# A change to a kernel

A Trainium2 kernel in raw Bass. Each change is traced through the code before it is run; then its result is given, and at the end why.

## The inputs

From the reference program:

~~~python
D_MODEL = 1024
BATCH = 1
SEQ = 256
DEPTH = 2
HEAD_DIM = 64
A_WIDTH = D_MODEL // 2
A_HEADS = A_WIDTH // HEAD_DIM
CHUNK = 128
B_WIDTH = D_MODEL // 2
CONV_WIDTH = 31
IN_WIDTH = 2 * A_WIDTH + 2 * B_WIDTH
ATTN_HEADS = D_MODEL // HEAD_DIM
DILATED_PATTERNS = ((128, 1), (512, 4), (2048, 16))
BLOCK = 128
ROPE_THETA = 10000.0
D_FF = 2816
FFN_CONV_WIDTH = 3
EPS = 1e-6
NEG = -1e30
DEPTH_2 = 1
N_BRANCH = 3
BRANCH_WIDTH = 512
SSM_HEADS = 8
SSM_HEAD_DIM = 64
SSM_INNER = 512
SSM_GROUPS = 2
SSM_STATE = 128
SSM_CONV = 4
SSD_CHUNK = 128
SSM_XBC = SSM_INNER + 2 * SSM_GROUPS * SSM_STATE
SB_HEADS = 4
SB_HEAD_DIM = 128
SB_INNER = 512
SB_BLOCK = 128
GDN_HEADS = 4
GDN_HEAD_DIM = 128
GDN_INNER = 512
GDN_CONV = 4
GDN_CHUNK = 64
MOE_GROUPS = 4
EXPERTS_PER_GROUP = 8
N_EXPERTS = 32
MOE_TOP_K = 2
EXPERT_FF = 512
MOE_BLOCK = 128
IN_SPLITS = (SSM_INNER, SSM_XBC, SSM_HEADS, 3 * SB_INNER, 3 * GDN_INNER, GDN_HEADS, GDN_HEADS, GDN_INNER, N_BRANCH * D_MODEL)
def setup_inputs(seed=0):
    out = dict(first_inputs(seed))
    for name, value in second_inputs(seed + 1).items():
        if name != "x":
            out[name + "_2"] = value
    return out
def setup_inputs(seed=0):
    import zlib
    import numpy as np
    out = dict(_drawn_inputs(seed))
    spreads = {}
    factors = {'even_b_in': 2.859,
     'even_v_ln_g': 6.631,
     'even_v_ln_b': 7.511,
     'even_b_s': 4.526,
     'even_conv_ln_g': 4.176,
     'even_conv_ln_b': 5.17,
     'odd_norm_g': 6.122,
     'ffn_norm_g': 2.906,
     'ffn_conv_b': 2.672,
     'norm_mix_2': 7.35,
     'norm_ffn_2': 6.083,
     'ssm_conv_b_2': 32.589,
     'ssm_d_2': 64.0,
     'ssm_norm_2': 29.573,
     'sb_q_norm_2': 8.0,
     'sb_k_norm_2': 8.0,
     'gdn_norm_2': 8.0,
     'b_group_2': 64.0,
     'b_router_2': 8.0}
    for name, (base, spread) in spreads.items():
        noise = np.random.default_rng([zlib.crc32(name.encode()), seed]).standard_normal(out[name].shape)
        drawn = base * np.exp(spread * noise) if base else spread * noise
        out[name] = jnp.asarray(drawn.astype(out[name].dtype))
    for name, factor in factors.items():
        out[name] = (out[name] * factor).astype(out[name].dtype)
    return out
~~~

## The kernel

This version passes the check below. Parts that the changes do not touch are left out, as marked.

~~~python
from contextlib import ExitStack
import numpy as np
import concourse.bass as bass
from concourse import mybir
F32 = mybir.dt.float32
F32R = mybir.dt.float32r
I32 = mybir.dt.int32
ALU = mybir.AluOpType
ACT = mybir.ActivationFunctionType
AX = mybir.AxisListType.X
ds = bass.ds
P = 128
T = 256
NT = T // P
D = 1024
KD = D // P
HALF = 512
KH = HALF // P
CONV = 31
FF = 2816
KF = FF // P
HEADS = 16
HD = 64
EPS = 1e-6
NEG = -1e30
RING = 4
ADA = 24
ARING = 3
E = 32
EG = 4
SLOTS = 64
PASSES = T // SLOTS
NE = E * PASSES
Z0, XBC0, DT0, SB0, GQ0, GAB0, GG0, BR0 = 0, 512, 1536, 1544, 3080, 4616, 4624, 5136
LN_PANELS = 16
OUT0 = LN_PANELS
QKV1 = OUT0 + KD + 3 * KF
OUT1 = QKV1 + 3 * KD
BLOCK2 = OUT1 + KD + 3 * KF
PANELS = BLOCK2 + 40 + 36 + KD
def is_split(n):
# ... lines 42 to 52 stand in the diff
             ("ffn_cb", 2 * 44), ("final_norm", 8), ("c", 8), ("b_ada", 48), ("norm_mix", 8), ("norm_ffn", 8),
             ("ssm_cw", 32), ("ssm_cb", 8), ("ssm_norm", 4), ("ssm_d", 4), ("sb_qn", 1), ("sb_kn", 1),
             ("gdn_cw", 48), ("gdn_norm", 1)]
    at, out = 0, {}
    for name, n in sizes:
        out[name] = (at, n)
        at += n
    return out, at
def const_arrays():
    j = np.arange(P)[:, None]
    t = np.arange(P)[None, :]
    same = (j // 64) == (t // 64)
    d = np.arange(P) % HD
    inv = (10000.0 ** (-np.arange(HD // 2, dtype=np.float32) / np.float32(HD // 2))).astype(np.float32)
    ang = (np.arange(T, dtype=np.float32)[None, :] * inv[d % 32][:, None]).astype(np.float32)
    swap = np.zeros((P, P), np.float32)
    for p in range(P):
        if p % HD < 32:
            swap[p + 32, p] = -1.0
        else:
            swap[p - 32, p] = 1.0
    def pattern_bias(q0, k0):
        q = q0 + np.arange(P)[:, None]
        k = k0 + np.arange(P)[None, :]
        n = np.zeros((P, P))
        for dil in (1, 4, 16):
            n += (k <= q) & ((q - k) % dil == 0) & ((q - k) // dil <= P)
        return np.where(n > 0, np.log(np.maximum(n, 1)), NEG)
    out = {
        "eps": np.full((P, 1), EPS), "one": np.ones((P, 1)), "ones": np.ones((P, P)),
# ... lines 83 to 104 left out
    def __call__(self, sem, k=1):
# ... lines 106 to 116 left out
def program(nc, A, out):
# ... lines 118 to 120 left out
    with ctx:
        def sb(name, shape, dt=F32):
            return ctx.enter_context(nc.sbuf_tensor(name, shape, dt))
        def sem(name):
            return ctx.enter_context(nc.semaphore(name))
# ... lines 126 to 130 left out
        ring = sb("ring", [P, RING, D])
        colp = sb("colp", [P, ncols])
        nconst = sum(v.shape[1] for v in consts.values())
# ... lines 134 to 136 left out
        gains = sb("gains", [P, 2 * KD])
        modrow = sb("modrow", [P, 512])
        c_act = sb("c_act", [P, KD])
        ARENA = 33008
        K, at = {}, 0
        for name, v in consts.items():
            K[name] = cst[:, at:at + v.shape[1]]
            at += v.shape[1]
        def col(name, i=0, n=1):
            a = cols[name][0] + i
            return colp[:, a:a + n]
        with ExitStack() as first_block:
            def sb1(name, shape, dt=F32, stack=first_block):
                return stack.enter_context(nc.sbuf_tensor(name, shape, dt))
            aring = sb1("aring", [P, ARING, 2 * D])
            w_hi, w_lo = sb1("w_hi", [P, RING, D], F32R), sb1("w_lo", [P, RING, D], F32R)
            r_hi, r_lo = sb1("r_hi", [P, KD, T], F32R), sb1("r_lo", [P, KD, T], F32R)
            with ExitStack() as mixers:
                MIXERS = 14528
                mixers_t = sb1("mixers", [P, MIXERS], stack=mixers)
            hid_hi, hid_lo = sb1("hid_hi", [P, KF, T], F32R), sb1("hid_lo", [P, KF, T], F32R)
            ub = sb1("ub", [P, 4, T])
            sgf = sb1("sgf", [P, 2, T])
        arena_t = sb("arena", [P, ARENA])
        lin = [ctx.enter_context(nc.psum_tensor(f"lin{b}", [P, 512], F32)) for b in range(4)]
        stat = ctx.enter_context(nc.psum_tensor("stat", [P, 4, T], F32))
        mixp = ctx.enter_context(nc.psum_tensor("mixp", [P, 4, T], F32))
        consts_loaded = sem("consts_loaded")
        extra_loaded = sem("extra_loaded")
        panel_loaded = [sem(f"panel_loaded{b}") for b in range(RING)]
# ... lines 167 to 173 stand in the diff
        sums_ready = sem("sums_ready")
        ln_done = sem("ln_done")
        rs_ready = sem("rs_ready")
        mean_ready = sem("mean_ready")
        centred = sem("centred")
        h_ready = sem("h_ready")
        dve_step = sem("dve_step")
        act_step = sem("act_step")
# ... lines 182 to 187 stand in the diff
        vt_ready = sem("vt_ready")
        vt_copied = sem("vt_copied")
        mixed_ready = sem("mixed_ready")
        ya_ready = sem("ya_ready")
        yb_normed = sem("yb_normed")
        yb_ready = sem("yb_ready")
        rot_ready = sem("rot_ready")
        qk_ready = sem("qk_ready")
        vt1_ready = sem("vt1_ready")
        vt1_copied = sem("vt1_copied")
        scores_ready = sem("scores_ready")
        scores_read = sem("scores_read")
        max_ready = sem("max_ready")
        exp_ready = sem("exp_ready")
        probs_ready = sem("probs_ready")
        pt_ready = sem("pt_ready")
        pt_copied = sem("pt_copied")
        o_ready = sem("o_ready")
        o_copied = sem("o_copied")
        ada_loaded = [sem(f"ada_loaded{b}") for b in range(ARING)]
        ada_done = sem("ada_done")
        modrow_ready = sem("modrow_ready")
        mod_turned = sem("mod_turned")
        mod_read = sem("mod_read")
        stored = sem("stored")
        events = {}
        def ev(name):
            if name not in events:
                events[name] = sem(name)
            return events[name]
# ... lines 218 to 233 left out
        beta, beta_in, eg, beg, kdec = (buf(NT, 4) for _ in range(5))
# ... lines 235 to 238 left out
        g_kt, g_vt, g_er, g_kb, g_qd, g_dec, g_mt, g_at, g_d, g_dt, g_w, g_ml, g_r2 = (buf(4, T) for _ in range(13))
# ... lines 240 to 258 left out
        e_hg, e_hgT_flat, e_sg, e_hid, e_yb = buf(512, of=a), buf(512, of=a), buf(T, of=a), buf(T, of=a), buf(512, of=a)
        e_hgT = e_hgT_flat.rearrange("p (j h s) -> p j h s", j=4, h=2)
        e_dT = buf(512, of=a)
        e_hidT = e_dT[:, 0:T].rearrange("p (j h s) -> p j h s", j=2, h=2)
        rankp, wp = buf(NT, NE + 2, of=a), buf(NT, NE + 2, of=a)
        r_lg, r_ml, r_oh1, r_oh2, assign, r_rank = (buf(NT, n, of=a) for n in (36, E, E, E, E, E))
        r_goh, r_ge = buf(NT, EG, of=a), buf(NT, EG, of=a)
        r_best, r_at, r_m1, r_m2, r_e2, r_pg, r_w1, r_w2 = (buf(NT, of=a) for _ in range(8))
        r_cnt = buf(1, of=a)
        flag_i = ctx.enter_context(nc.sbuf_tensor("flag_i", [P, 1], I32))[:, :]
        M = {n: sem(f"moe_{n}") for n in ("gu_loaded0", "gu_loaded1", "d_loaded0", "d_loaded1", "sel", "selw", "hg", "hgT",
                                          "silu", "hid", "dT", "yb", "A", "B", "C", "D", "E", "F", "y", "flag")}
        class Panels:
            def __init__(self, eng):
                self.eng, self.n, self.free = eng, 0, [0] * 4
            def done(self, j=0, it=None, per=RING):
                self.eng.wait_ge(panel_done, self.n + j + 1 if it is None else it * per + (self.n + j + 1))
                return (self.n + j) % RING
            def taken(self, j, it=None, per=1):
                b = (self.n + j) % RING
                v = self.free[b] + j // RING + 1
                self.eng.wait_ge(bank_free[b], v if it is None else it * per + v)
            def advance(self, k):
                for _ in range(k):
                    self.free[self.n % RING] += 1
                    self.n += 1
            def advance_down(self):
                self.n += KF
                self.free = [f + 1 for f in self.free]
            def settled(self):
# ... lines 289 to 297 stand in the diff
        v0 = a.take(KH * T).rearrange("p (k t) -> p k t", k=KH)
        sg0 = a.take(KH * T).rearrange("p (k t) -> p k t", k=KH)
        hc0 = a.take(KH * (T + PADC)).rearrange("p (k t) -> p k t", k=KH)
        cv0 = a.take(KH * T).rearrange("p (k t) -> p k t", k=KH)
        xc0 = a.take(KH * T).rearrange("p (k t) -> p k t", k=KH)
        vt0 = a.take(NT * HALF).rearrange("p (c f) -> p c f", c=NT)
        ws0 = a.take(8 * P).rearrange("p (h t) -> p h t", h=8)
        wsm0 = a.take(8 * P).rearrange("p (h t) -> p h t", h=8)
        bs0 = a.take(4 * P).rearrange("p (j t) -> p j t", j=4)
        a = Arena(mixers_t, MIXERS)
        qk1 = a.take(16 * T).rearrange("p (k t) -> p k t", k=16)
        qs1 = a.take(2 * T).rearrange("p (k t) -> p k t", k=2)
        rc1 = a.take(2 * T).rearrange("p (k t) -> p k t", k=2)
        v1 = a.take(8 * T).rearrange("p (k t) -> p k t", k=8)
        vt1 = a.take(NT * D).rearrange("p (c f) -> p c f", c=NT)
        SC = 3 * P
        s1 = a.take(4 * SC).rearrange("p (b s) -> p b s", b=4)
        p1 = a.take(4 * SC).rearrange("p (b s) -> p b s", b=4)
        pt1 = a.take(4 * SC).rearrange("p (b s) -> p b s", b=4)
        mx1 = a.take(2 * HEADS)
        l1 = a.take(2 * HEADS)
        r1 = a.take(2 * HEADS)
        block = ctx.enter_context(nc.Block())
        def statbank(n):
            return stat[:, 2 * (n % 2):2 * (n % 2) + 2, :].rearrange("p a t -> p (a t)")
        def mixbank(n):
            return mixp[:, 2 * (n % 2):2 * (n % 2) + 2, :].rearrange("p a t -> p (a t)")
        def downbank(n):
            return statbank(n) if n < 2 else mixbank(n)
        @block.sync
        def _(sp):
# ... lines 329 to 331 left out
            def load_panel(j=None, it=None, per=RING):
                n = n_panels[0] + (j or 0)
                slot = n % RING
                if n >= RING and is_split(n - RING):
                    wait_split(sp, n - RING, it)
                elif it is not None:
# ... lines 338 to 340 left out
                if it is None:
                    src = A["panels"][n, :, :]
                else:
                    src = A["panels"][ds(it * per + n, 1), :, :].rearrange("o p k -> p (o k)")
                sp.dma_start(ring[:, slot, :], src).then_inc(panel_loaded[slot], 16)
                if it is None:
                    n_panels[0] += 1
            def load_panels(count):
                for _ in range(count):
                    load_panel()
            def load_loop(count):
                with sp.Fori(0, count // RING) as it:
# ... lines 353 to 372 left out
            for _ in range(4):
# ... lines 374 to 381 left out
            def load_ffn(ada=0):
                load_panels(4)
                load_ada(ada)
                load_loop(2 * KF - 4)
# ... lines 386 to 395 left out
            load_panels(PANELS - BLOCK2)
            panels_seen.advance(LN_PANELS + KD + 2 * KF)
            panels_seen.advance_down()
            panels_seen.advance(3 * KD)
            panels_seen.advance(KD + 2 * KF)
            panels_seen.advance_down()
            panels_seen.advance(PANELS - BLOCK2)
            panels_seen.settled()
            def load_expert(e, s, before=None):
                if before is not None:
# ... lines 406 to 409 left out
                if before is not None:
# ... lines 411 to 415 left out
            with sp.Fori(1, E // 2) as it:
                for s in range(2):
                    load_expert(ds(it * 2 + s, 1), s, it * 2 + (s - 1))
            sp.wait_ge(M["flag"], 1)
            more = sp.value_load(flag_i[0:1, 0:1], min_val=0, max_val=1)
            with sp.If(more == 1):
                for p in range(1, PASSES):
                    with sp.Fori(0, E // 2) as it:
                        for s in range(2):
                            load_expert(ds(it * 2 + s, 1), s, it * 2 + (s - 1 + p * E))
# ... lines 426 to 429 left out
        @block.tensor
        def _(pe):
            seen = Seen()
            panels = Panels(pe)
            def panel(j=0, it=None, per=RING):
                n = panels.n + j
                v = 16 * (n // RING + 1)
                pe.wait_ge(panel_loaded[n % RING], v if it is None else it * (16 * per // RING) + v)
                return n % RING
            def bank(b, it=None, per=1, later=0):
                v = panels.free[b] + later
                if it is not None:
# ... lines 442 to 448 left out
            def split_matmul(o, w, r, start, stop):
                slot, c = w
                pe.matmul(o, w_hi[:, slot, c], r[0], start=start, stop=False, skip_group_check=True)
                pe.matmul(o, w_hi[:, slot, c], r[1], start=False, stop=False, skip_group_check=True)
                return pe.matmul(o, w_lo[:, slot, c], r[0], start=False, stop=stop, skip_group_check=True)
            def split_linear(b, first=False):
                for i in range(KD):
                    if first:
# ... lines 457 to 460 left out
            def product(b, rhs, k=KD, first=False):
                w = ring[:, b, 0:k * P].rearrange("p (k n) -> p k n", k=k)
                for i in range(k):
                    if first:
# ... lines 465 to 467 left out
            def linear(rhs, count, k=KD, first=False):
                for m in range(count):
                    b = split_panel() if rhs is None else panel()
                    bank(b)
                    if rhs is None:
                        split_linear(b, first and m == 0)
                    else:
                        product(b, rhs, k, first and m == 0)
# ... lines 476 to 507 left out
            def ffn(chunk=None):
                for j in range(4):
                    b = split_panel(j)
                    bank(b)
                    split_linear(b, first=j == 0)
                if chunk is not None:
                    modulation_columns(mixbank(1), chunk)
                with pe.Fori(1, KF // 2) as it:
# ... lines 516 to 519 left out
                panels.advance(2 * KF)
                base = seen.now(act_tile)
                seen(act_tile, KF)
                if chunk is not None:
                    pe.wait_ge(mod_read, chunk + 1)
                def down(b, k, first, last):
                    parts = [t[:, k, :].rearrange("p k t -> p (k t)") for t in (hid_hi, hid_lo)]
                    for m in range(KD):
                        mm = split_matmul(downbank(m // 2)[:, (m % 2) * T:(m % 2 + 1) * T], (b, slice(m * P, (m + 1) * P)),
                                          parts, first and m % 2 == 0, last)
# ... lines 530 to 533 left out
                with pe.Fori(0, 4) as it:
                    for j in range(4):
                        pe.wait_ge(act_tile, it * 4 + (base + j + 3))
                        down(split_panel(j + 2, it), ds(it * 4 + (j + 2), 1), False, False)
                for k in range(18, KF):
                    pe.wait_ge(act_tile, base + k + 1)
                    down(split_panel(k), slice(k, k + 1), False, k == KF - 1)
# ... lines 541 to 543 left out
            def modulation(bank, first, count):
                for a in range(first, first + count):
# ... lines 546 to 562 left out
            for pair in range(4):
                linear(h, 2, first=pair == 0)
# ... lines 565 to 612 left out
            for n in range(16):
                linear(None, 1, first=n == 0)
# ... lines 615 to 688 left out
            def turned(dst, pairs, event):
                for i, s in enumerate(pairs):
                    mm = pe.transpose(dst[:, i * P:(i + 1) * P], s, K["ident"])
                mm.then_inc(event, 1)
            def branch_panels(i, first, last):
                for j in range(first, last):
# ... lines 695 to 698 left out
                    else:
                        w = ring[:, b, :].rearrange("p (k n) -> p k n", k=KH)
# ... lines 701 to 961 left out
            with pe.Fori(0, E // 2) as it:
# ... lines 963 to 966 left out
            with pe.If(more == 1):
                with pe.Fori(E // 2, NE // 2) as it:
# ... lines 969 to 973 left out
        @block.scalar
        def _(act):
# ... lines 976 to 980 left out
            next_split = [OUT0]
            def split_hi(upto):
                for n in range(next_split[0], upto):
                    next_split[0] = n + 1
                    if is_split(n):
                        act.wait_ge(panel_loaded[n % RING], 16 * (n // RING + 1))
                        act.wait_ge(panel_done, n - RING + 1)
                        act.activation(w_hi[:, n % RING, :], ring[:, n % RING, :], ACT.Copy).then_inc(w_hi_ready, 1)
            def split_hi_loop(n, it):
                act.wait_ge(panel_loaded[n % RING], it * 16 + 16 * (n // RING + 1))
                act.wait_ge(panel_done, it * RING + (n - RING + 1))
                act.activation(w_hi[:, n % RING, :], ring[:, n % RING, :], ACT.Copy).then_inc(w_hi_ready, 1)
            def stream_norm(first=False, down=False):
                for m in range(0, KD, 2 if down else 1):
                    if down:
                        act.wait_ge(bank_free[m // 2], panels.free[m // 2] + 1)
                    elif not first:
                        panels.taken(m)
                    n = 2 if down else 1
                    act.activation(sq[:, m:m + n, :], x[:, m:m + n, :], ACT.Square).then_inc(sq_ready, 1)
                    if not (first or down):
                        split_hi(min(panels.n + m + 5, panels.n + KD + 2))
                if down:
                    panels.advance_down()
                elif not first:
                    panels.advance(KD)
                norm_rest(1, D)
                if not first:
                    split_hi(panels.n + 4)
            def norm_rest(groups, width, at=0):
                act.wait_ge(sums_ready, seen(sums_ready))
                act.activation(rs[:, at:at + groups, :], stat[:, 0:groups, :], ACT.Ln, bias=K["eps"], scale=1.0 / width)\
                    .then_inc(ln_done, 1)
                act.wait_ge(ln_done, seen(ln_done))
                act.activation(rs[:, at:at + groups, :], rs[:, at:at + groups, :], ACT.Exp, scale=-0.5).then_inc(rs_ready, 1)
            def take(dst, func=ACT.Copy, **kw):
                b = panels.done()
                act.activation(dst, lin[b][:, 0:T], func, **kw).then_inc(bank_free[b], 1)
                panels.advance(1)
                if panels.n > OUT0:
                    split_hi(panels.n + RING)
            def tap0(dst, b, w, bias):
                act.activation(dst, lin[b][:, 0:T], ACT.Identity, bias=bias, scale=w).then_inc(tap0_done, 1)
            def ffn(l, first=None):
                if first is not None:
                    first()
# ... lines 1027 to 1032 stand in the diff
                            act.wait_ge(act_tile, it * 2 + (1 + l * KF + j // 2))
                        b = panels.done(j, it)
                        tile = j // 2 + KF * (j % 2)
                        tap0(ub[:, j, :], b, colp[:, ds(it * 2 + (w2 + tile), 1)], colp[:, ds(it * 2 + (cb + tile), 1)])
# ... lines 1037 to 1043 stand in the diff
                with act.Fori(0, 4) as it:
                    for j in range(4):
                        split_hi_loop(panels.n + 6 + j, it)
                next_split[0] = panels.n + KF
                split_hi(min(panels.n + KF + 2, BLOCK2))
            act.wait_ge(consts_loaded, 48)
            stream_norm(first=True)
            act.activation(c_act[:, :], col("c", 0, KD), ACT.Silu).then_inc(silu_done, 1)
            for j in range(4):
                take(sg0[:, j, :], ACT.Sigmoid, bias=col("b_in", 12 + j))
                panels.advance(1)
            for j in range(4):
                take(v0[:, j, :], ACT.Gelu_apprx_tanh, bias=col("b_in", 4 + j))
            def gelu_u(j):
                take(u0[:, j, :], ACT.Gelu_apprx_tanh, bias=col("b_in", j))
            def modulation_row(bank, chunk):
                act.wait_ge(ada_done, 8 * (chunk + 1))
                if chunk:
                    act.wait_ge(mod_turned, chunk)
                act.activation(modrow[:, :], bank, ACT.Copy).then_inc(modrow_ready, 1)
            def squares(k, n):
                act.wait_ge(centred, n)
                act.activation(sq[:, k:k + KH, :], (xc0, sg0)[n - 1], ACT.Square).then_inc(sq_ready, 1)
            gelu_u(0)
            squares(0, 1)
            gelu_u(1)
            norm_rest(1, HALF)
            gelu_u(2)
            split_hi(OUT0 + 2)
            gelu_u(3)
# ... lines 1074 to 1078 left out
            split_hi(OUT0 + 4)
            act.wait_ge(ya_ready, 1)
            act.activation(r_hi[:, 0:KH, :], cat[:, 0:KH, :], ACT.Copy).then_inc(yb_ready, 1)
            act.wait_ge(yb_normed, 1)
            for j in range(KH):
                act.activation(cat[:, KH + j, :], cv0[:, j, :], ACT.Silu, bias=col("cln_b", j)).then_inc(act_step, 1)
                act.wait_ge(act_step, seen(act_step))
                act.activation(r_hi[:, KH + j, :], cat[:, KH + j, :], ACT.Copy).then_inc(yb_ready, 1)
# ... lines 1087 to 1096 left out
            for i in range(HEADS + 2):
# ... lines 1098 to 1105 left out
                if i >= 2:
# ... lines 1107 to 1110 left out
                    act.activation(pt1[:, g % 4, :], statbank(g)[:, 0:SC], ACT.Copy).then_inc(pt_copied, 1)
# ... lines 1112 to 1117 left out
            def step(ins):
# ... lines 1119 to 1144 left out
            step(act.activation(spe, spin, ACT.Abs))
            step(act.activation(spe, spe, ACT.Exp, scale=-1.0))
# ... lines 1147 to 1155 left out
            def gates(i, first, last):
                if i != BRANCHES[0] and first == 0:
                    act.wait_ge(gated, 8 * BRANCHES.index(i))
                for j in range(first, last):
# ... lines 1160 to 1191 left out
            for n in range(1, 6):
                act.wait_ge(ev("g_w_ready"), n)
                act.activation(g_w, mixp[:, :, :], ACT.Copy).then_inc(ev("g_w_copied"), 1)
                gates(0, 3 + n, 4 + n)
            act.wait_ge(ev("g_solved"), 2)
            act.activation(g_w, mixp[:, :, :], ACT.Copy).then_inc(ev("g_wt_copied"), 1)
# ... lines 1198 to 1211 left out
            for k in range(2):
                step(act.activation(b_l[:, 2 * k:2 * k + 2, :], zbanks(k), ACT.Abs))
            step(act.activation(b_l, b_l, ACT.Exp, scale=-1.0))
            act.activation(b_l, b_l, ACT.Ln, bias=K["one"]).then_inc(ev("b_l_ready"), 1)
            gates(2, 3, 6)
            act.wait_ge(ev("b_lb_ready"), 1)
            act.activation(b_l, b_lb, ACT.Exp).then_inc(ev("b_exp_ready"), 1)
            gates(2, 6, 12)
            gates(1, 0, 12)
            stream_norm()
            shifted(1)
            for g in range(4):
                act.wait_ge(ev("ht_turned"), g + 1)
                act.activation(h_tm[:, g // 2, (g % 2) * 512:(g % 2 + 1) * 512], mixbank(1), ACT.Copy).then_inc(ev("ht_copied"), 1)
            act.wait_ge(ev("route_in"), 1)
            act.activation(r_ge, r_ge, ACT.Exp).then_inc(ev("group_exp"), 1)
            act.wait_ge(ev("top_in"), 1)
            act.activation(r_e2, r_e2, ACT.Exp).then_inc(ev("top_exp"), 1)
            act.wait_ge(M["B"], 1)
            act.activation(e_hgT_flat, statbank(1), ACT.Copy).then_inc(M["hgT"], 1)
            def moe_step(it, s):
                act.wait_ge(M["C"], it * 2 + (s + 1))
                act.wait_ge(M["hid"], it * 2 + (s + 1))
                act.activation(e_sg, mixbank(0)[:, 0:T], ACT.Silu).then_inc(M["silu"], 1)
                act.wait_ge(M["B"], it * 2 + (s + 2))
                act.activation(e_hgT_flat, statbank(1), ACT.Copy).then_inc(M["hgT"], 1)
                act.wait_ge(M["E"], it * 2 + (s + 1))
                act.activation(e_yb, statbank(1), ACT.Copy).then_inc(M["yb"], 1)
            with act.Fori(0, E // 2) as it:
                moe_step(it, 0)
                moe_step(it, 1)
            act.wait_ge(M["flag"], 1)
            more = act.value_load(flag_i[0:1, 0:1], min_val=0, max_val=1)
            with act.If(more == 1):
# ... lines 1246 to 1262 stand in the diff
            panels = Panels(dve)
            def link(ins):
                ins.then_inc(dve_step, 1)
                dve.wait_ge(dve_step, seen(dve_step))
            next_split = [OUT0]
            def split_lo(upto):
                for n in range(next_split[0], upto):
                    next_split[0] = n + 1
# ... lines 1271 to 1278 stand in the diff
                    .then_inc(w_split, 1)
            def split_stream(gain):
                dve.wait_ge(rs_ready, seen(rs_ready))
                at = {}
                for k in range(KD + 2):
                    if k < KD:
                        dve.scalar_tensor_tensor(h[:, k, :], x[:, k, :], gain(k), rs[:, 0, :], ALU.mult, ALU.mult)\
                            .then_inc(dve_step, 1)
                        at["whole", k] = seen(dve_step)
                    if 1 <= k <= KD:
                        dve.wait_ge(dve_step, at["whole", k - 1])
                        dve.tensor_copy(r_hi[:, k - 1, :], h[:, k - 1, :]).then_inc(dve_step, 1)
                        at["hi", k - 1] = seen(dve_step)
                    if k >= 2:
                        dve.wait_ge(dve_step, at["hi", k - 2])
                        dve.tensor_tensor(r_lo[:, k - 2, :], h[:, k - 2, :], r_hi[:, k - 2, :].bitcast(F32), ALU.subtract)\
                            .then_inc(h_ready, 1)
            def split_rows(tiles, src):
                link(dve.tensor_copy(r_hi[:, tiles, :], src))
                return dve.tensor_tensor(r_lo[:, tiles, :], src, r_hi[:, tiles, :].bitcast(F32), ALU.subtract)
            def scale_stream(gain, event):
                dve.wait_ge(rs_ready, seen(rs_ready))
                for k in range(KD):
                    dve.scalar_tensor_tensor(h[:, k, :], x[:, k, :], gain(k), rs[:, 0, :], ALU.mult, ALU.mult).then_inc(event, 1)
            def residual(count, gate=None):
                for m in range(count):
                    b = panels.done()
                    if gate is None:
                        ins = dve.tensor_tensor(x[:, m, :], x[:, m, :], lin[b][:, 0:T], ALU.add)
                    else:
                        ins = dve.scalar_tensor_tensor(x[:, m, :], lin[b][:, 0:T], gate(m), x[:, m, :], ALU.mult, ALU.add)
                    ins.then_inc(bank_free[b], 1)
                    panels.advance(1)
                    if panels.n <= BLOCK2:
                        split_lo(min(panels.n + 4, panels.n - m + KD + 1))
            def ffn(l):
                panels.settled()
                split_stream(lambda k: col("ffn_norm", l * KD + k))
                split_lo(panels.n + 4)
                first = cols["ffn_cw"][0] + l * 3 * 2 * KF
                base = seen.now(dve_step)
# ... lines 1320 to 1330 stand in the diff
                    step = base
                    for j in range(4):
                        b = (panels.n + j) % 4
                        dve.wait_ge(tap0_done, it * 4 + (taps + j + 1))
                        tile = first + j // 2 + KF * (j % 2)
# ... lines 1336 to 1360 stand in the diff
                    modulations(mixbank(1), 1)
                for n in range(4, 6):
                    split_lo_loop(panels.n + n)
                with dve.Fori(0, 4) as it:
                    for j in range(4):
                        split_lo_loop(panels.n + 6 + j, it)
                next_split[0] = panels.n + KF
                split_lo(min(panels.n + KF + 2, BLOCK2))
                dve.wait_ge(panel_done, panels.n + KF)
                for b in range(4):
                    dve.tensor_tensor(x[:, 2 * b:2 * b + 2, :], x[:, 2 * b:2 * b + 2, :],
                                      downbank(b).rearrange("p (m t) -> p m t", m=2), ALU.add).then_inc(bank_free[b], 1)
                panels.advance_down()
            def modulations(bank, chunk):
                dve.wait_ge(mod_turned, chunk + 1)
                out, bias = (ap.rearrange("p (j i) -> p i j", j=4) for ap in (mod[:, 16 * chunk:16 * chunk + 16],
                                                                            col("b_ada", 16 * chunk, 16)))
                dve.tensor_tensor(out, bank[:, 0:16].rearrange("p (i j) -> p i j", i=4), bias, ALU.add).then_inc(mod_read, 1)
            for half in range(2):
                dve.memset(hc0[:, 2 * half:2 * half + 2, 0:PADC], 0.0).then_inc(act_tile, 1)
            dve.wait_ge(act_tile, 2)
            dve.wait_ge(consts_loaded, 48)
            scale_stream(lambda k: col("even_norm", k), h_ready)
            taps, last = [0] * KH, [0] * KH
            def gate_tile(j):
                panels.taken(0)
                b = panels.done(1)
                dve.scalar_tensor_tensor(hc0[:, j, PADC:], lin[b][:, 0:T], col("b_in", 8 + j), sg0[:, j, :], ALU.add, ALU.mult)\
                    .then_inc(bank_free[b], 1)
                panels.advance(2)
                dve.wait_ge(bank_free[b], panels.free[b])
            def convolve(tiles, rounds):
                for _ in range(rounds):
# ... lines 1394 to 1398 left out
                            dve.wait_ge(conv_step, last[j])
                            ins = dve.scalar_tensor_tensor(cv0[:, j, :], hc0[:, j, tap:tap + T], w, cv0[:, j, :], ALU.mult, ALU.add)
                        ins.then_inc(conv_step, 1)
                        taps[j], last[j] = tap + 1, seen(conv_step)
            def centre(dst, src, mean, n):
                dve.wait_ge(mean_ready, n)
                dve.tensor_tensor(dst, src, mean.unsqueeze(1).broadcast_to([P, KH, T]), ALU.subtract).then_inc(centred, 1)
                dve.wait_ge(centred, n)
            gate_tile(0)
            convolve((0,), 16)
            dve.wait_ge(extra_loaded, 80)
            link(dve.tensor_tensor(wsm0, ws0, K["upto"].unsqueeze(1).broadcast_to([P, 8, P]), ALU.mult))
            gate_tile(1)
            convolve((0, 1), 9)
            gate_tile(2)
            convolve((0, 1, 2), 6)
            gate_tile(3)
            convolve((1, 2, 3), 16)
            panels.advance(4)
            panels.settled()
            centre(xc0, v0, mixp[:, 0, :], 1)
            convolve((2, 3), 9)
            convolve((3,), 6)
            panels.advance(4)
            dve.wait_ge(rs_ready, seen(rs_ready))
            for j in range(KH):
                dve.scalar_tensor_tensor(v0[:, j, :], xc0[:, j, :], col("vln_g", j), rs[:, 0, :], ALU.mult, ALU.mult)\
                    .then_inc(v_scaled, 1)
            dve.wait_ge(conv_step, CONV * KH)
            centre(sg0, cv0, lin[3][:, 0:T], 2)
# ... lines 1429 to 1434 stand in the diff
                s = slice(c * P, (c + 1) * P)
                ins = dve.tensor_tensor(xc0[:, :, s], mixp[:, :, s], bs0, ALU.add)
            link(ins)
            dve.tensor_tensor(cat[:, 0:KH, :], xc0, u0, ALU.mult).then_inc(ya_ready, 1)
            dve.wait_ge(rs_ready, seen(rs_ready))
            for j in range(KH):
                ins = dve.scalar_tensor_tensor(cv0[:, j, :], sg0[:, j, :], col("cln_g", j), rs[:, 1, :], ALU.mult, ALU.mult)
            ins.then_inc(yb_normed, 1)
            for j in range(1 + KH):
                tiles = slice(0, KH) if j == 0 else slice(KH + j - 1, KH + j)
# ... lines 1445 to 1450 stand in the diff
            split_stream(lambda k: col("odd_norm", k))
            split_lo(panels.n + 4)
            for n in range(16):
                panels.taken(0)
                panels.advance(1)
                link(dve.tensor_tensor(rc1[:, 0, :], qs1[:, n % 2, :], K["cos"], ALU.mult))
                dve.wait_ge(rot_ready, n + 1)
                link(dve.tensor_tensor(rc1[:, 1, :], stat[:, 2 * (n % 2), :], K["sin"], ALU.mult))
                dve.tensor_tensor(qk1[:, n, :], rc1[:, 0, :], rc1[:, 1, :], ALU.add).then_inc(qk_ready, 1)
                dve.wait_ge(qk_ready, n + 1)
                split_lo(panels.n + 4)
            panels.advance(8)
            split_lo(panels.n)
            for g in range(4):
                dve.wait_ge(vt1_ready, g + 1)
                dve.tensor_copy(vt1[:, g // 2, (g % 2) * 512:(g % 2 + 1) * 512], mixbank(g)).then_inc(vt1_copied, 1)
            a0 = list(K).index("bias00")
            bias_at = sum(v.shape[1] for v in list(consts.values())[:a0])
            bias = cst[:, bias_at:bias_at + SC]
            for i in range(HEADS + 3):
                if i < HEADS:
                    dve.wait_ge(scores_ready, i + 1)
                    if i >= 4:
                        dve.wait_ge(exp_ready, i - 3)
                    dve.scalar_tensor_tensor(s1[:, i % 4, :], mixbank(i)[:, 0:SC], HD ** -0.5, bias, ALU.mult, ALU.add)\
                        .then_inc(scores_read, 1)
                    dve.wait_ge(scores_read, i + 1)
                    for c, (a0, a1) in enumerate(((0, P), (P, 3 * P))):
                        ins = dve.tensor_reduce(mx1[:, 2 * i + c:2 * i + c + 1], s1[:, i % 4, a0:a1], AX, ALU.max, negate=True)
                    ins.then_inc(max_ready, 1)
# ... lines 1481 to 1492 left out
                if i == HEADS + 1:
                    split_lo(OUT1 + 1)
            split_lo(OUT1 + 4)
# ... lines 1496 to 1535 left out
            convs = [4 * KF]
# ... lines 1537 to 1539 left out
            link(dve.tensor_tensor(mdif, cums[:, :, 16:24], cums[:, :, 0:8], ALU.subtract))
            dve.tensor_tensor(gdif, cums[:, :, 12:16], cums[:, :, 8:12], ALU.subtract).then_inc(ev("cums_copied"), 1)
# ... lines 1542 to 1576 left out
            def rows_to_decays(dst, ps, cum, mask):
                for c in range(NT):
                    s = slice(c * P, (c + 1) * P)
                    ins = dve.tensor_tensor(dst[:, :, s], ps[:, :, s], cum(c).unsqueeze(2).broadcast_to([P, 4, P]), ALU.subtract)
# ... lines 1581 to 1653 left out
            link(dve.tensor_tensor(flat(g_dt), masks("ident"), flat(g_dt), ALU.subtract))
# ... lines 1655 to 1657 left out
            dve.tensor_tensor(flat(g_d), masks("ident"), flat(g_d), ALU.subtract).then_inc(ev("g_d_ready"), 1)
            dve.wait_ge(ev("g_d_ready"), 1)
            gate_branch(0, 0)
            for n in range(1, 6):
# ... lines 1662 to 1664 left out
                if n < 5:
                    link(dve.tensor_tensor(flat(g_ml), flat(g_mt), masks(f"lowT{n + 1}"), ALU.mult))
                    dve.wait_ge(ev("g_dd_ready"), n)
                    link(dve.tensor_tensor(g_dt, g_dt, stat[:, :, :], ALU.subtract))
                    dve.tensor_tensor(g_d, g_d, mixp[:, :, :], ALU.subtract).then_inc(ev("g_d_ready"), 1)
                    dve.wait_ge(ev("g_d_ready"), n + 1)
                else:
                    dve.tensor_tensor(g_dt, g_dt, stat[:, :, :], ALU.subtract).then_inc(ev("g_dt_final"), 1)
# ... lines 1673 to 1676 left out
            for ch in range(4):
                c, o = ch // 2, 64 * (ch % 2)
                vn, u = g_ml[o:o + 64, :, c * P:(c + 1) * P], g_kb[o:o + 64, :, c * P:(c + 1) * P]
                if ch:
                    dve.wait_ge(ev("g_ws_ready"), ch)
                    dve.tensor_tensor(vn, u, mixbank(0)[o:o + 64, :].rearrange("p (h d) -> p h d", h=4), ALU.subtract)\
# ... lines 1683 to 1717 left out
            for k in range(2):
                s = slice(2 * k, 2 * k + 2)
                dve.scalar_tensor_tensor(b_lb[:, s, :], zbanks(k), 0.0, b_l[:, s, :], ALU.min, ALU.subtract)
# ... lines 1721 to 1727 left out
            for k in range(2):
                s = slice(2 * k, 2 * k + 2)
                ins = dve.tensor_tensor(b_lb[:, s, :], b_lb[:, s, :], zbanks(k), ALU.subtract)
# ... lines 1731 to 1765 left out
            dve.tensor_tensor(r_ge, groups, wide(r_best, EG), ALU.subtract).then_inc(ev("route_in"), 1)
# ... lines 1767 to 1779 left out
            dve.tensor_tensor(r_e2, r_m2, r_m1, ALU.subtract).then_inc(ev("top_in"), 1)
# ... lines 1781 to 1822 left out
            def moe_step(it, s):
                dve.wait_ge(M["A"], it * 2 + (s + 1))
                select(e_sel[:, s, :, :], ds(it * 2 + (s + 2), 1))
# ... lines 1826 to 1829 left out
                weigh(e_selw[:, 1 - s, :, :], ds(it * 2 + (s + 1), 1))
                dve.wait_ge(M["A"], it * 2 + (s + 3))
                gathered()
            with dve.Fori(0, E // 2) as it:
# ... lines 1834 to 1836 left out
            with dve.If(more == 1):
                with dve.Fori(E // 2, NE // 2) as it:
# ... lines 1839 to 1845 left out
def kernel(**inputs):
# ... lines 1847 to 1865 left out
    def ffn(l):
        up = columns(g["ffn_w_up"][l]).reshape(2, KF, P, D).transpose(1, 0, 2, 3).reshape(2 * KF, P, D)
        return [up, g["ffn_w_down"][l].reshape(KF, P, D)]
# ... lines 1869 to 1874 left out
    for first, end in ((XBC0, DT0), (Z0, XBC0), (GQ0, GAB0), (SB0, GQ0), (GG0, BR0)):
        stream.append(columns(w_in[:, first:end]))
# ... lines 1877 to 1886 left out
    layout, _ = col_layout()
# ... lines 1888 to 1908 left out
~~~

## The check

Each version is built for the chip and then run in the instruction-level simulator with its race detector on. The run must end, and the outputs must be finite and agree with the reference within bounds. A version can fail by a data race, a semaphore race, a deadlock, NaN or inf, wrong values, a read of memory that it has not written, or a refusal by the build. The simulator fills memory that was never written with NaN and refuses most reads of bytes that still belong to an earlier tile. The race detector takes semaphore waits and drains, with what follows from them, as order. Queue order serves between TensorE's matmuls and transposes, except in the row-tile case below; on another engine it does not order a compute instruction's write after an earlier compute instruction's read, whatever the distance. It also counts as data races, when nothing orders them, two engines on one PSUM bank and 32-partition quadrant, reads included; two matmuls from different row tiles of one tiling mode into one bank and quadrant; and two Pool instructions in which different Q7 cores both read or both write the same 16 partitions, the cores being counted from each operand's start partition. A wait on an engine's compute instruction covers its earlier compute instructions. Most reads of SBUF or PSUM bytes last written under another tensor's name are refused, padding included.

## Change 1, to the kernel above

~~~diff
--- before.py
+++ after.py
@@ -42,11 +42,8 @@
     return OUT0 <= n < BLOCK2
 def splits_before(n):
     return sum(is_split(m) for m in range(n))
-POOL_SLOT = 3
-def on_pool(n):
-    return n % RING == POOL_SLOT or OUT0 <= n < OUT0 + RING
-def lower_parts(n, pool):
-    return sum(is_split(m) and on_pool(m) == pool for m in range(n))
+def splits_up_to(n):
+    return splits_before(n) + 1
 def col_layout():
     sizes = [("even_norm", 8), ("b_in", 16), ("vln_g", 4), ("vln_b", 4), ("conv_w", CONV * 4), ("conv_b", 4),
              ("cln_g", 4), ("cln_b", 4), ("odd_norm", 8), ("ffn_norm", 16), ("ffn_cw", 2 * 3 * 44),
@@ -167,7 +164,6 @@
         panel_done = sem("panel_done")
         w_hi_ready = sem("w_hi_ready")
         w_split = sem("w_split")
-        w_split_pool = sem("w_split_pool")
         r_split = sem("r_split")
         bank_free = [sem(f"bank_free{b}") for b in range(4)]
         sq_ready = sem("sq_ready")
@@ -182,6 +178,8 @@
         tap0_done = sem("tap0_done")
         silu_done = sem("silu_done")
         act_tile = sem("act_tile")
+        gated_tile = sem("gated_tile")
+        hid_hi_ready = sem("hid_hi_ready")
         conv_step = sem("conv_step")
         v_scaled = sem("v_scaled")
         v_normed = sem("v_normed")
@@ -289,9 +287,8 @@
                 for b in range(4):
                     self.eng.wait_ge(bank_free[b], self.free[b])
         def wait_split(eng, n, it=None):
-            event = w_split_pool if on_pool(n) else w_split
-            v = lower_parts(n, on_pool(n)) + 1
-            eng.wait_ge(event, v if it is None else it * (1 if on_pool(n) else RING - 1) + v)
+            v = splits_up_to(n)
+            eng.wait_ge(w_split, v if it is None else it * RING + v)
         a = Arena(mixers_t, MIXERS)
         PADC = CONV - 1
         u0 = a.take(KH * T).rearrange("p (k t) -> p k t", k=KH)
@@ -1027,6 +1024,10 @@
                 w2 = cols["ffn_cw"][0] + (l * 3 + 2) * 2 * KF
                 cb = cols["ffn_cb"][0] + l * 2 * KF
                 act.activation(sgf[:, 0, 0:1], K["one"], ACT.Silu)
+                def hidden_hi(it, i):
+                    act.wait_ge(gated_tile, it * 2 + (l * KF + i + 1))
+                    act.activation(hid_hi[:, ds(it * 2 + i, 1), :].rearrange("p k t -> p (k t)"), sgf[:, i, :], ACT.Copy)\
+                        .then_inc(hid_hi_ready, 1)
                 with act.Fori(0, KF // 2) as it:
                     for j in range(4):
                         if j % 2 == 0:
@@ -1037,7 +1038,10 @@
                         if j % 2 == 1:
                             panels.taken(j - 1, it)
                             act.activation(sgf[:, j // 2, :], ub[:, j - 1, :], ACT.Silu).then_inc(silu_done, 1)
+                        if j == 2:
+                            hidden_hi(it, 0)
                         split_hi_loop(panels.n + j + RING, it)
+                    hidden_hi(it, 1)
                 panels.advance(2 * KF)
                 for n in range(4, 6):
                     split_hi_loop(panels.n + n, 0)
@@ -1246,17 +1250,6 @@
                 with act.Fori(E // 2, NE // 2) as it:
                     moe_step(it, 0)
                     moe_step(it, 1)
-        @block.gpsimd
-        def _(pool):
-            for n in range(OUT0, OUT0 + RING):
-                pool.wait_ge(w_hi_ready, splits_before(n) + 1)
-                pool.tensor_tensor(w_lo[:, n % RING, :], ring[:, n % RING, :], w_hi[:, n % RING, :].bitcast(F32),
-                                   ALU.subtract).then_inc(w_split_pool, 1)
-            first = OUT0 + RING + (POOL_SLOT - OUT0) % RING
-            with pool.Fori(0, (BLOCK2 - first + RING - 1) // RING) as it:
-                pool.wait_ge(w_hi_ready, it * RING + (splits_before(first) + 1))
-                pool.tensor_tensor(w_lo[:, POOL_SLOT, :], ring[:, POOL_SLOT, :], w_hi[:, POOL_SLOT, :].bitcast(F32),
-                                   ALU.subtract).then_inc(w_split_pool, 1)
         @block.vector
         def _(dve):
             seen = Seen()
@@ -1271,8 +1264,6 @@
                     if is_split(n):
                         split_lo_loop(n)
             def split_lo_loop(n, it=None):
-                if on_pool(n):
-                    return
                 v = splits_before(n) + 1
                 dve.wait_ge(w_hi_ready, v if it is None else it * RING + v)
                 dve.tensor_tensor(w_lo[:, n % RING, :], ring[:, n % RING, :], w_hi[:, n % RING, :].bitcast(F32), ALU.subtract)\
@@ -1320,11 +1311,8 @@
                 taps = l * 2 * KF
                 def hidden(t, it, i):
                     return t[:, ds(it * 2 + i, 1), :].rearrange("p k t -> p (k t)")
-                def hidden_hi(it, i, step):
-                    dve.wait_ge(dve_step, it * 8 + step)
-                    dve.tensor_copy(hidden(hid_hi, it, i), sgf[:, i, :]).then_inc(dve_step, 1)
-                def hidden_lo(it, i, step):
-                    dve.wait_ge(dve_step, it * 8 + step)
+                def hidden_lo(it, i):
+                    dve.wait_ge(hid_hi_ready, it * 2 + (l * KF + i + 1))
                     dve.tensor_tensor(hidden(hid_lo, it, i), sgf[:, i, :], hidden(hid_hi, it, i).bitcast(F32), ALU.subtract)\
                         .then_inc(act_tile, 1)
                 with dve.Fori(0, KF // 2) as it:
@@ -1336,25 +1324,21 @@
                         dve.scalar_tensor_tensor(ub[:, j, 1:T], lin[b][:, 0:T - 1], colp[:, ds(it * 2 + (tile + 2 * KF), 1)],
                                                  ub[:, j, 1:T], ALU.mult, ALU.add).then_inc(dve_step, 1)
                         tap1 = step = step + 1
-                        if j == 2:
-                            hidden_hi(it, 0, step - 1)
-                            step += 1
                         if j < 3:
                             split_lo_loop(panels.n + j + RING, it)
-                        dve.wait_ge(dve_step, it * 8 + tap1)
+                        dve.wait_ge(dve_step, it * 4 + tap1)
                         dve.scalar_tensor_tensor(ub[:, j, 2:T], lin[b][:, 0:T - 2], colp[:, ds(it * 2 + tile, 1)],
                                                  ub[:, j, 2:T], ALU.mult, ALU.add).then_inc(bank_free[b], 1)
                         if j == 2:
-                            hidden_lo(it, 0, step)
+                            hidden_lo(it, 0)
                         if j % 2 == 1:
                             dve.wait_ge(silu_done, it * 2 + (1 + l * KF + j // 2 + 1))
                             panels.taken(j, it)
-                            dve.tensor_tensor(sgf[:, j // 2, :], sgf[:, j // 2, :], ub[:, j, :], ALU.mult).then_inc(dve_step, 1)
-                            step += 1
+                            dve.tensor_tensor(sgf[:, j // 2, :], sgf[:, j // 2, :], ub[:, j, :], ALU.mult)\
+                                .then_inc(gated_tile, 1)
                     split_lo_loop(panels.n + 3 + RING, it)
-                    hidden_hi(it, 1, step)
-                    hidden_lo(it, 1, step + 1)
-                seen(dve_step, 4 * KF)
+                    hidden_lo(it, 1)
+                seen(dve_step, 2 * KF)
                 panels.advance(2 * KF)
                 if l == 0:
                     modulations(statbank(1), 0)
@@ -1429,6 +1413,7 @@
             for c in range(NT):
                 dve.wait_ge(vt_ready, c + 1)
                 dve.tensor_copy(vt0[:, c, :], mixbank(c)).then_inc(vt_copied, 1)
+            split_lo(OUT0 + 2)
             dve.wait_ge(mixed_ready, 1)
             panels.settled()
             for c in range(NT):
@@ -1445,6 +1430,7 @@
                 dve.wait_ge(yb_ready, j + 1)
                 dve.tensor_tensor(r_lo[:, tiles, :], cat[:, tiles, :], r_hi[:, tiles, :].bitcast(F32), ALU.subtract)\
                     .then_inc(r_split, 1)
+            split_lo(OUT0 + 4)
             residual(8)
             ffn(0)
             panels.settled()
~~~

### Trace

1. The diff in order.
- `on_pool` and `lower_parts` are replaced by `splits_up_to`, and semaphore `w_split_pool` is removed.
- `gated_tile` and `hid_hi_ready` are added.
- `wait_split` counts only `w_split`, RING per loop trip.
- ScalarE gets `hidden_hi`, which reads `sgf` and writes `hid_hi`.
- The Pool block that wrote `w_lo` goes.
- VectorE splits every panel, and its `hidden_hi` is removed. `dve_step` goes from 8 to 4 per trip, and the gating multiply increments `gated_tile`.
- `split_lo(OUT0 + 2)` and `split_lo(OUT0 + 4)` are added on VectorE.

2. Constants: OUT0=16, QKV1=16+8+66=90, OUT1=114, BLOCK2=114+8+66=188. VectorE must therefore post 172 increments of `w_split`. Panel n waits for n-16+1: panel 16 for 1, panel 19 for 4, panel 187 for 172. One FFN trip covers four consecutive panels, all split, so `it * RING` is the right stride.

3. Are all 172 posted, once each and in order?
- Panels 16, 17 come from the first new call and 18, 19 from the second.
- `residual(8)` starts at panels.n=16. At m=0 n becomes 17 and the bound is min(21, 26)=21, so it posts 20. At m=3 it posts 23. At m=7 the bound is min(28, 26)=26.
- `ffn(0)` posts up to 28, with panels.n=24. Loop trip 0 posts 28, 29, 30 under `j < 3`, then 31 from `split_lo_loop(panels.n + 3 + RING, it)`. Trip 5 posts 48..51 and trip 10 posts 68..71.
- After the advance n=68. The two calls post 72, 73 and the four-trip loop 74..89. `next_split` is 90, and 90, 91 follow.
- Odd mixer: `split_lo(94)`, then sixteen trips from 95 to 110, then `split_lo(114)`. Attention posts 114, then 115..117. The second FFN has n=122, then n=166 for down; its last loop ends at 187, and the BLOCK2 bound stops it there.
The count closes at 172.

4. Can the early VectorE splits stall for ever? `split_lo(OUT0 + 2)` needs `w_hi_ready` 2. ScalarE posts it in `split_hi(OUT0 + 2)`, after `gelu_u(2)` and before `gelu_u(3)`. Its needs are `panel_done` 13 and 14, from PE products before OUT0, and the first `norm_rest`, fed by `centre(xc0, ..., 1)`, which VectorE has issued. `split_lo(OUT0 + 4)` needs `w_hi_ready` 4, and `split_hi(OUT0 + 4)` stands before ScalarE's `ya_ready` wait. No circle appears in the printed lines.

5. SP now loads panel 22 only after `w_split` 3, which follows the `r_split` loop, later than Pool gave it. Would anything before that loop need an SP load queued behind panel 22? The printed needs are `extra_loaded` 80 and `consts_loaded`. The first was needed before `centre` 1, hence before any w_hi and before panel 20 could load even earlier. The PE modulation placement and SP's lines 353 to 381 are left out; the printed `load_ada` call follows the FFN's first four panels. Nothing printed makes a cycle.

6. FFN trip on ScalarE against VectorE.
- j=0, 1: ScalarE does both `tap0`, then silu 0 and the split of n+5. VectorE does taps, splits n+4 and n+5, waits `silu_done`, gates, and posts `gated_tile` 1.
- j=2: ScalarE does `tap0`, waits `gated_tile` 1, copies, and splits n+6. VectorE's split of n+6 waits for that ScalarE split, which needs the gate VectorE has already issued. Then `hidden_lo(it, 0)` waits `hid_hi_ready` 1.
- j=3: ScalarE takes `bank_free[2]`, posts silu 1, splits n+7, waits `gated_tile` 2 and copies. VectorE gates before its split of n+7, then runs `hidden_lo(it, 1)`.
Each wait points to an instruction issued beforehand on the other queue. Beyond its own load, panel n+7's w_hi needs only `panel_done` of panel n+3, already needed for `tap0`.

7. New semaphore values. `gated_tile` gets 2 per trip, 22 per layer, and the wait is `it*2 + l*KF + i + 1`: trip 0 gives 1, 2; trip 5 gives 11, 12; trip 10 gives 21, 22; layer 1 starts at 23. `hid_hi_ready` matches. Each has a single producing engine, and each wait names a definite increment.

8. `dve_step`: four tap1 increments per trip, 44 over 11 trips, equal to `2 * KF`. `step = base` each trip, so waits are base+1..base+4 at trip 0 and base+41..base+44 at trip 10. Nothing left in the trip increments it. The removed steps took two waits with them: copy after gate is now ordered by `gated_tile`, and subtract after copy by `hid_hi_ready`. Tap2 to gate keeps `panels.taken(j, it)`.

9. `sgf` reuse: could ScalarE's silu in trip 1 overwrite `sgf[:, 0]` while its own copy or VectorE still reads? At j=0 it waits `act_tile` 2+1+l*KF. With the two memset increments counted, that is `hidden_lo(0, 0)` complete. That subtract itself waited `hid_hi_ready`, so the copy has ended too. At j=2 the value 4 covers tile 1. `ub[:, 0]` and `ub[:, 1]` are covered by the same chain, and `ub[:, 2]`, `ub[:, 3]` by value 4.

10. `hid_hi` shares bytes with `mixers_t`, and its writer is now ScalarE. Do earlier mixer readers end first? VectorE's earlier work is covered by the `gated_tile` wait. PE's is covered by `panel_done`. ScalarE's own reads of `cv0` are posted through `yb_ready`, which VectorE waited on before gating. In layer 1, PE's layer-0 reads precede the panel completions ScalarE has awaited. When layer 1's mixer writes `qs1` over tiles 16 and 17, the chain subtract, `act_tile`, PE down, `panel_done` covers it. PE's wait on `act_tile` covers `hid_hi` transitively, through VectorE's wait.

11. `w_lo` slot 3 on VectorE: the write waits w_hi, which waited `panel_done` n-3, so PE's read of panel n-4 has ended. SP refills `ring` after `w_split`, which follows both readers.

12. Legality: ScalarE writes [P, 256] F32R in SBUF, as it does for `r_hi`. The table page of the Trainium skill (ScalarE: Activation LUTs) says copy is in every set, so Silu is not disturbed. The new tensor_tensor calls read SBUF at partition 0. All other bytes of `w_lo` and `hid_hi` have a writer before their read.

13. No fault follows from the printed lines. The riskiest new access is ScalarE's write of `hid_hi` and read of `sgf`, closed by `act.wait_ge(gated_tile, ...)` and `dve.wait_ge(hid_hi_ready, ...)`. The residual risk is the later release of panels 22 and 23 against unprinted loads. A pass is expected.

Verdict before the run: it passes the check (chance of passing: 86 in 100).

### Result

The version passed the check. It also gave the right result on a Trainium2 chip.

## Why change 1 passed

A near version deadlocked:

~~~text
DeadlockException: Deadlock detected!
simulate(): machine quiescent with 18 timeline(s) still parked — deadlock:
  core 0 I-1141: parked on SemWait { wait: SyncWait { sync_type: semaphore, id: 108, ant_name: Some("w_split"), wait_mode: sem_ge_imm, wait_value: Some(1), wait_reg: None }, receive_overhead_ns: 12 }
  core 0 I-116: parked on SemWait { wait: SyncWait { sync_type: semaphore, id: 108, ant_name: Some("w_split"), wait_mode: sem_ge_imm, wait_value: Some(1), wait_reg: None }, receive_overhead_ns: 0 }
[cut]
~~~

From that version to this one:

~~~diff
--- before.py
+++ after.py
@@ -1414,4 +1414,5 @@
                 dve.wait_ge(vt_ready, c + 1)
                 dve.tensor_copy(vt0[:, c, :], mixbank(c)).then_inc(vt_copied, 1)
+            split_lo(OUT0 + 2)
             dve.wait_ge(mixed_ready, 1)
             panels.settled()
@@ -1430,4 +1431,5 @@
                 dve.tensor_tensor(r_lo[:, tiles, :], cat[:, tiles, :], r_hi[:, tiles, :].bitcast(F32), ALU.subtract)\
                     .then_inc(r_split, 1)
+            split_lo(OUT0 + 4)
             residual(8)
             ffn(0)
~~~

The fragile place is the first increment of `w_split`. TensorE needs value 1 before its split product of panel 16, and SP needs it before loading panel 20 into the same ring slot, through `wait_split(sp, n - RING, it)`.

The removed Pool block produced panels 16 to 19 on its own queue. Now only VectorE can, and `residual(8)` is too late for the first. It runs `b = panels.done()`, a wait for `panel_done` 17, before its own `split_lo`. Panel 16's completion needs `w_split` 1, so that wait would never end.

`split_lo(OUT0 + 2)` and `split_lo(OUT0 + 4)` stand ahead of `residual(8)` and post values 1 to 4 first. Their own `w_hi_ready` waits are fed by ScalarE's `split_hi(OUT0 + 2)` and `split_hi(OUT0 + 4)`, which stand before its `ya_ready` wait.

The near version lacks exactly these two calls, and its message shows two instructions, I-1141 and I-116, parked on `w_split` with value 1. They are likely TensorE's panel-16 wait and SP's panel-20 wait; the message names no engine. By the code, either call alone would supply value 1 (not run). The rule comes from the code: a queue blocked in a wait cannot reach its later increment.

The trace in hindsight. The forecast was right. Steps 3 and 4 decided it: step 3 places panels 16 to 19 in the new calls before `residual(8)`, and step 4 shows that those calls can be fed. Neither says that `residual(8)` would close a cycle without them, and step 13 names the `hid_hi` and `sgf` accesses as riskiest.

Step 6 is false for layer 1: "ScalarE takes `bank_free[2]`". There panels.n is 122, so `panels.taken(2, it)` gives (122 + 2) % 4 = bank 0; bank 2 holds for layer 0, where n is 24. The ordering argument survives. Step 4 also calls the `norm_rest` fed by `centre(xc0, ..., 1)` the first; `stream_norm(first=True)` has already run one, so `norm_rest(1, HALF)` is ScalarE's second. The argument is unchanged.

Step 5 rested on left-out SP and TensorE lines, and step 4 on printed waits around left-out ones. The run settles their doubt about later loads of panels 22 and 23.

To carry over. When a producer moves from its own queue onto a queue that also waits for the consumer's result, check that the first item is produced before that queue's first such wait. Matching the total increments does not show this.
